# A change to a kernel

A Trainium2 kernel in Tile. Each change is traced through the code before it is run; then its result is given, and at the end why.

## The inputs

From the reference program:

~~~python
D_MODEL = 1024
BATCH = 1
SEQ = 512
DEPTH = 1
DEC_BATCH = 8
DEC_SEQ = 8
PAST_LEN = 4096
PAGE_SIZE = 128
SSM_INNER = D_MODEL
SSM_HEAD_DIM = 64
SSM_HEADS = SSM_INNER // SSM_HEAD_DIM
SSM_GROUPS = 2
SSM_STATE = 128
SSM_CONV = 4
SSM_CHUNK = 64
SSM_CONV_DIM = SSM_INNER + 2 * SSM_GROUPS * SSM_STATE
ML_HEADS = 4
ML_V_DIM = D_MODEL // ML_HEADS
ML_QK_DIM = ML_V_DIM // 2
ML_INNER = ML_HEADS * ML_V_DIM
ML_QK_WIDTH = ML_HEADS * ML_QK_DIM
ML_CHUNK = 64
MIX_WIDTH = SSM_INNER + ML_INNER
IN_WIDTH = SSM_INNER + SSM_CONV_DIM + SSM_HEADS + 2 * ML_QK_WIDTH + ML_INNER + 2 * ML_HEADS + ML_INNER
N_MEM = 256
X_HEADS = 4
X_HEAD_DIM = D_MODEL // X_HEADS
X_WIDTH = X_HEADS * X_HEAD_DIM
FFN_HIDDEN = ((8 * D_MODEL + 3 * 256 - 1) // (3 * 256)) * 256
EPS = 1e-6
kernel_name = 'hymba_ssd_mlstm_memxattn_step'
~~~

The reference program's inputs, by name, type and shape:

~~~text
x_prompt: float32 [1, 512, 1024]
x_sample: float32 [8, 8, 1024]
mem_prompt: float32 [1, 256, 1024]
state_ssm: float32 [1, 8, 16, 64, 128]
state_conv: float32 [1, 8, 3, 1536]
state_mlstm_c: float32 [1, 8, 4, 128, 256]
state_mlstm_n: float32 [1, 8, 4, 128]
state_mlstm_m: float32 [1, 8, 4]
cache_mem_k: float32 [1, 8, 256, 4, 256]
cache_mem_v: float32 [1, 8, 256, 4, 256]
g_pre_mix: float32 [1, 1024]
w_in: float32 [1, 1024, 5656]
conv_w: float32 [1, 4, 1536]
conv_b: float32 [1, 1536]
dt_bias: float32 [1, 16]
a_log: float32 [1, 16]
d_skip: float32 [1, 16]
g_ssm_out: float32 [1, 1024]
b_igate: float32 [1, 4]
b_fgate: float32 [1, 4]
g_mlstm_out: float32 [1, 1024]
w_out: float32 [1, 2048, 1024]
g_post_mix: float32 [1, 1024]
g_mem: float32 [1, 1024]
w_mem_k: float32 [1, 1024, 1024]
w_mem_v: float32 [1, 1024, 1024]
g_pre_x: float32 [1, 1024]
w_xq: float32 [1, 1024, 1024]
w_xo: float32 [1, 1024, 1024]
g_post_x: float32 [1, 1024]
g_pre_ffn: float32 [1, 1024]
w_gate: float32 [1, 1024, 2816]
w_up: float32 [1, 1024, 2816]
w_down: float32 [1, 2816, 1024]
g_post_ffn: float32 [1, 1024]
~~~

## The kernel

This version passes the check below. Parts that the changes do not touch are left out, as marked.

~~~python
from contextlib import ExitStack
import ml_dtypes
import numpy as np
import concourse.bacc as bacc
import concourse.bass as bass
import concourse.tile as tile
from concourse import mybir
from concourse.bass_utils import run_bass_kernel_spmd
F32 = mybir.dt.float32
F32R = mybir.dt.float32r
BF16 = mybir.dt.bfloat16
AF = mybir.ActivationFunctionType
# ... lines 13 to 15 left out
P = 128
# ... lines 17 to 93 left out
def build(nc, tc, ctx, I, O):
    V, A, G, S, TE = nc.vector, nc.scalar, nc.gpsimd, nc.sync, nc.tensor
    mm = TE.matmul
    cp = ctx.enter_context(tc.tile_pool(name="const", bufs=1))
    wp = ctx.enter_context(tc.tile_pool(name="weights", bufs=1))
# ... lines 99 to 102 left out
    spb = ExitStack()
# ... lines 104 to 131 left out
    def hi_lo(pool=None):
        hi = (pool or wp).tile([P, 1024], F32R, name="whi", tag="whi", bufs=NWX if pool else 3)
        if pool:
            pool.tile([P, 32], F32, name="shift", tag="shift")
        return hi, (pool or wp).tile([P, 1024], F32R, name="wlo", tag="wlo", bufs=NWX if pool else 3)
    def split_w(src, n=1024, cut=CUT, acc=False, pool=None, to=None, raw=None, piece=None, behind=None, after=None):
        if raw is None:
            raw = wp.tile([P, 1024], F32, name="raw", tag="raw", bufs=2)
        loads.append(S.dma_start(raw[:, :n], src))
        if to:
            with tc.issue_after(after.ins) if after else ExitStack():
                A.copy(to[0], raw[:, :n])
            with tc.issue_after(behind.ins) if behind else ExitStack():
                for a in range(0, n, piece or n):
                    b = a + (piece or n)
                    wlows.append(V.tensor_tensor(to[1][:, a:b], raw[:, a:b], to[0][:, a:b].bitcast(F32), op=ALU.subtract))
            return to
        hi, lo = hi_lo(pool)
        casts.append(A.copy(hi[:, :n], raw[:, :n]))
        for e, a, b in ((V, 0, cut), (G, cut, n)):
# ... lines 152 to 154 left out
            elif b > a:
                e.tensor_tensor(lo[:, a:b], raw[:, a:b], hi[:, a:b].bitcast(F32), op=ALU.subtract)
        return hi, lo
    def split(hi, lo, src, eng=None, cast=None):
        c = (cast or A.copy)(hi, src)
        (eng or V).tensor_tensor(lo, src, hi.bitcast(F32), op=ALU.subtract)
        return c
    products = []
    def gemm(ps, units, xh, xl, t0, n, k0=0, k1=None, order=None, late=0):
        tiles = [(hi[:, j * P:(j + 1) * P], lo[:, j * P:(j + 1) * P]) for hi, lo, nk in units for j in range(nk)]
        order = order or range(len(tiles))
        for i, k in list(enumerate(order))[k0:k1]:
# ... lines 167 to 182 left out
    def rstd_cols(ssq, chunks, name, d=1024.0, alloc=None):
        nch = len(chunks)
        ps = (alloc or BP)("ps_ss")
        for j in range(nch):
            for i, t_ in enumerate(ssq):
# ... lines 188 to 190 left out
    def turn_sums(ps, c0, ssq, chunks, out):
        for c, (t0, _) in enumerate(chunks):
# ... lines 193 to 214 left out
        V.tensor_tensor(a, y, y, op=ALU.mult)
        V.scalar_tensor_tensor(a, a, -0.5, v, op0=ALU.mult, op1=ALU.mult)
        rops.append(V.scalar_tensor_tensor(r, a, 1.5, y, op0=ALU.add, op1=ALU.mult))
        return r
    def rstd_rows(rc, chunks, out, alloc=None, copy=None):
        for c0 in range(0, len(chunks), 3):
# ... lines 221 to 224 left out
            for j, (t0, n) in enumerate(part):
# ... lines 226 to 232 left out
    def add_sq(pool, ssq, src, j, w=T, eng=None, t0=0, q=None):
# ... lines 234 to 240 left out
    def load_mem(hl, raw):
        for k in range(KT):
            A.activation(hl[:, 0, k, :], raw[:, k, :], AF.Copy, scale=PAR("g_mem", k))
            V.scalar_tensor_tensor(hl[:, 1, k, :], raw[:, k, :], PAR("g_mem", k), hl[:, 0, k, :].bitcast(F32),
                                   op0=ALU.mult, op1=ALU.subtract)
    stv = ExitStack()
# ... lines 247 to 262 left out
    st = ExitStack()
# ... lines 264 to 267 left out
    for _ in range(NWARM):
        mm(psw[:, 0:256], wz[:, 0:128], wz, start=True, stop=True, skip_group_check=True)
    S.dma_start(par, I["par"])
    wl = [wp.tile([P, 1024], F32R, name="wlo", tag="wlo", bufs=3) for _ in range(2)]
    RT = {k: wp.tile([P, 3], F32, name=k + "_r", tag=k + "_r") for k in ("px0", "p30", "px1", "p31")}
    wi = [(wp.tile([P, 1024], F32R, name="whi", tag="whi", bufs=3), lo) for lo in wl]
    raws = [wp.tile([P, 1024], F32, name="raw", tag="raw", bufs=2) for _ in range(2)]
    for k in range(KT):
# ... lines 276 to 287 left out
        for t0, n in ([(0, T)] if k else HALVES):
            ts_ = slice(t0, t0 + n)
            uhk = A.activation(uh[:, k, ts_], xraw[:, k, ts_], AF.Copy, scale=PAR("g_pre", k))
            ulk = V.scalar_tensor_tensor(ul[:, k, ts_], xraw[:, k, ts_], PAR("g_pre", k), uh[:, k, ts_].bitcast(F32),
                                         op0=ALU.mult, op1=ALU.subtract)
        if k % 2 == 0:
            for i in range(2):
                with tc.issue_after(uhk.ins), tc.issue_after(ulk.ins):
                    split(wi[i][0][:, c], wi[i][1][:, c], raws[i][:, c], cast=None if k or i else lambda *_: None)
# ... lines 297 to 299 left out
    ps0 = [[GP("ps_in")[:, :n] for _, n in HALVES], [GP("ps_in")[:, :256], MP("ps_in")[:, :320]]]
# ... lines 301 to 308 left out
    with tc.issue_after(uhk.ins), tc.issue_after(ulk.ins):
        w2 = split_w(I["win"][3], cut=1024, raw=sp.tile([P, 1024], F32, name="raw2"))
# ... lines 311 to 315 left out
    ps0.append([MP("ps_in")[:, :n] for _, n in HALVES])
    gemm(ps0[2][0], [(*w2, KT)], U, UL, 0, 256)
    stop = gemm(ps0[2][1], [(*w2, KT)], U, UL, 256, 320, 0, NSS)
    with tc.issue_after(stop.ins), tc.high_priority(offset=300):
# ... lines 320 to 331 left out
    with tc.issue_after(stop.ins), tc.high_priority(offset=300):
# ... lines 333 to 336 left out
    def fetch(i, cut=CUT):
        with tc.issue_after(pows[0].ins), tc.issue_after(rops[0].ins):
            with ExitStack() as after:
# ... lines 340 to 342 left out
    def in_tile(i, evac, cut=CUT):
# ... lines 344 to 349 left out
        else:
# ... lines 351 to 355 left out
            with tc.issue_after(behind[i].ins) if i in behind else ExitStack():
# ... lines 357 to 359 left out
    V.tensor_scalar(ghalf, ghalf, 0.5, None, op0=ALU.mult)
    stb = ExitStack()
# ... lines 362 to 368 left out
    stgp = ExitStack()
# ... lines 370 to 376 left out
    def gate_tile():
# ... lines 378 to 380 left out
        h3, l3 = [w.rearrange("p (k c) -> p k c", c=P) for w in (hi, lo)]
        V.tensor_copy(h3[:, :, 64:104], l3[:, :, 0:40])
# ... lines 383 to 393 left out
    st = ExitStack()
# ... lines 395 to 399 left out
    def conv_tile(j, dst):
# ... lines 401 to 408 left out
        with ExitStack() as after:
# ... lines 410 to 456 left out
    V.tensor_scalar(pl, e1, L1P[9], None, op0=ALU.mult)
    for k in range(8, -1, -1):
        V.scalar_tensor_tensor(pl, pl, L1P[k], e1, op0=ALU.add, op1=ALU.mult)
    V.scalar_tensor_tensor(pl, x36, 0.0, pl, op0=ALU.max, op1=ALU.add)
# ... lines 461 to 463 left out
    V.tensor_tensor_scan(cum, rmask, la, 0.0, op0=ALU.mult, op1=ALU.add)
    r4 = slice(32, 36)
    r1 = row("r1", 100)
    with tc.issue_after(pows[0].ins):
        G.memset(r1, 0.0)
    A.copy(r1[0:16, :], cum[0:16, :])
    A.copy(r1[32:48, :], pl[0:16, :])
    i2, mrw, mp = row("i2"), row("mrw", tag="xg"), row("mp", tag="pl")
    l2, gpr = row("l2", tag="e1"), row("gpr", tag="rmask")
    G.tensor_copy(l2[r4, :], la[r4, :])
    G.memset(l2[r4, TP:T:8], NEG)
# ... lines 475 to 478 left out
    V.tensor_tensor_scan(mrw[r4, :], l2[r4, :], i2[r4, :], 0.0, op0=ALU.add, op1=ALU.max)
# ... lines 480 to 484 left out
    V.tensor_tensor(sx[r4, :], cum[r4, :], mrw[r4, :], op=ALU.subtract)
    sx_done = V.tensor_tensor(sx[r4, :], sx[r4, :], mp[r4, :], op=ALU.add)
    V.tensor_tensor(gpr[r4, :], ig[r4, :], cum[r4, :], op=ALU.subtract)
    V.tensor_tensor(gpr[r4, :], gpr[r4, :], mp[r4, :], op=ALU.subtract)
    r2 = row("r2", 4, tag="i2")
    A.copy(r1[64:68, :], gpr[r4, :])
    A.copy(r1[96:100, :], sx[r4, :])
    A.copy(r2, mrw[r4, :])
    V.tensor_copy(cdup, cum[0:16, TP:T].unsqueeze(1).to_broadcast([16, 2, TS]))
    A.copy(mrow, r2[:, TP:T])
    btt, d1t = row("btt", 48, BF16, tag="ig"), row("d1t", 48, tag="e1")
    for st_, src, n in ((cumst, cum[0:16, :], 16), (sxst, sx[r4, :], 4)):
# ... lines 497 to 501 left out
        with tc.issue_after(sx_done.ins):
            V.tensor_tensor(d1, src, bt, op=ALU.subtract)
        V.tensor_copy(bt, d1)
        A.copy(st_[32:32 + n, :], bt)
        V.tensor_tensor(d1, d1, bt, op=ALU.subtract)
        A.copy(st_[64:64 + n, :], d1)
    with tc.issue_after(products[140].ins), tc.high_priority(offset=1000):
        psc = MP("ps_ct")
        for c in range(4):
            TE.transpose(psc[:, c * 104:c * 104 + 100], r1[:, c * P:(c + 1) * P], ident[0:100, 0:100])
            TE.transpose(psc[:, c * 104 + 100:c * 104 + 104], r2[:, c * P:(c + 1) * P], ident[0:4, 0:4])
        A.copy(CT[:, 0:4, :], psc[:, 0:416].rearrange("p (c k) -> p c k", c=4))
        psc = MP("ps_ct2")
        TE.transpose(psc[:TS, 0:100], r1[:, TP:T], ident[0:100, 0:100])
        TE.transpose(psc[:TS, 100:104], r2[:, TP:T], ident[0:4, 0:4])
# ... lines 517 to 520 left out
        V.tensor_tensor(wend[:, 0:4, :], en[:, :, 0:16], CT[:, 0:4, 0:16], op=ALU.subtract)
# ... lines 522 to 526 left out
        V.tensor_tensor(wend[:TS, 4, :], pse[:TS, 0:16], CT[:TS, 4, 0:16], op=ALU.subtract)
# ... lines 528 to 535 left out
    S.dma_start(O["mo"][:, 0:1], r2[:, 511:512])
    S.dma_start(O["mo"][:, 1:9], r2[:, 519:576:8])
    stgp.close()
    y = xs
    st = ExitStack()
# ... lines 541 to 617 left out
    def stacks(pool, a, b, hb, nb=1):
# ... lines 619 to 624 left out
        V.tensor_tensor(sa_[l, :], a[r, :], sa_[r, :].bitcast(F32), op=ALU.subtract)
        A.copy(sb_[r, :], b[r, :])
        V.tensor_tensor(sb_[o, :], b[r, :], sb_[r, :].bitcast(F32), op=ALU.subtract)
        A.copy(sb_[l, :], b[r, :])
        return sa_, sb_
    st2 = ExitStack()
# ... lines 631 to 658 left out
    for g in range(2):
# ... lines 660 to 666 left out
        V.tensor_tensor(lm, pb3[:TS], CT[:TS, 4, 8 * g:8 * g + 8].unsqueeze(2).to_broadcast([TS, 8, TS]), op=ALU.subtract)
# ... lines 668 to 687 left out
    for b in range(4):
        hns = [sd.tile([P, 16, 64], F32, name="h0", tag="t4", bufs=4) for _ in range(2)]
# ... lines 690 to 697 left out
        for hb in range(2):
# ... lines 699 to 701 left out
            with tc.issue_after(mults[7].ins) if b == 2 else ExitStack():
# ... lines 703 to 728 left out
    def gemm_tok(src, xh_, xl_, chunks, evac, cut=CUT, units=None):
        units = units or [split_w(src[:, i, :], cut=cut) for i in range(2)]
        ps = GP("ps_v")
        for c, (t0, n) in enumerate(chunks):
# ... lines 733 to 742 left out
    def values(g):
        units, banks = {}, {}
        def unit(u):
            units[u] = split_w(I["wv"][g][:, u, :], cut=1024)
# ... lines 747 to 752 left out
        def products(u, c, first, last):
# ... lines 754 to 770 left out
            if n == TS:
                o = vts[:TS, 2 * g:2 * g + 2, 0:256]
                with tc.issue_after(exps[13].ins) if g else ExitStack():
# ... lines 774 to 778 left out
        for u in range(4):
            with tc.issue_after(added[0].ins) if g == 0 and u < 2 else ExitStack():
# ... lines 781 to 793 left out
    st = ExitStack()
    mp_ = st.enter_context(tc.tile_pool(name="mlp", bufs=1, reuse_waits="tile"))
    def head_norm(num, ex, n4, pool, jk):
        ss = pool.tile([P, n4], F32, name="hn_ss", tag="hn_ss", bufs=2)
        for c in range(n4):
            A.activation(jk, num[:, c, 0:256], AF.Square, accum_out=ss[:, c:c + 1])
        d = pool.tile([P, n4], F32, name="hn_d", tag="hn_d", bufs=2)
        den = num[:, :, 256:257].rearrange("p c o -> p (c o)")
        V.scalar_tensor_tensor(d, den, -1.0, den, op0=ALU.mult, op1=ALU.max)
        V.tensor_tensor(d, d, ex, op=ALU.max)
        V.reciprocal(d, d)
        v = pool.tile([P, n4], F32, name="hn_v", tag="hn_v", bufs=2)
        yy = pool.tile([P, n4], F32, name="hn_y", tag="hn_y", bufs=2)
        a = pool.tile([P, n4], F32, name="hn_a", tag="hn_a", bufs=2)
        V.tensor_tensor(v, d, d, op=ALU.mult)
        V.tensor_tensor(v, v, ss, op=ALU.mult)
        V.tensor_scalar(v, v, 1.0 / 256.0, EPS, op0=ALU.mult, op1=ALU.add)
        G.tensor_tensor(yy, v, C32("nhalf")[:, :n4], op=ALU.pow)
        V.tensor_tensor(a, yy, yy, op=ALU.mult)
        V.scalar_tensor_tensor(a, a, -0.5, v, op0=ALU.mult, op1=ALU.mult)
        V.scalar_tensor_tensor(a, a, 1.5, yy, op0=ALU.add, op1=ALU.mult)
        V.tensor_tensor(a, a, d, op=ALU.mult)
        return a
    for h in range(4):
        q, k = qk[:, h, :], qk[:, 4 + h, :]
        psb = MP("ps_d")
        mm(psb, sel[:68, h:h + 1].to_broadcast([68, P]), sxst[:, 0:TP], start=True, stop=True)
        qs = mp_.tile([P, 384], F32, name="qs", tag="qs", bufs=2)
        A.activation(qs, psb[:, P:TP], AF.Exp)
        G.tensor_tensor(qs, qs, q[:, P:TP], op=ALU.mult)
        dm = mp_.tile([P, 512], F32, name="dm", tag="dm", bufs=2)
        for c in range(4):
            V.scalar_tensor_tensor(dm[:, c * P:(c + 1) * P], psb[:, c * P:(c + 1) * P], CT[:, c, 64 + h:65 + h],
                                   C16("maskp"), op0=ALU.add, op1=ALU.add)
        A.activation(dm, dm, AF.Exp)
        pss = MP("ps_s")
        for c in range(4):
            mm(pss[:, c * P:(c + 1) * P], k[:, c * P:(c + 1) * P], q[:, c * P:(c + 1) * P], start=True, stop=True,
               skip_group_check=True)
        V.tensor_tensor(dm, dm, pss, op=ALU.mult)
        psk = MP("ps_k")
        for c in range(4):
            TE.transpose(psk[:, c * P:(c + 1) * P], k[:, c * P:(c + 1) * P], ident)
        kw = mp_.tile([P, 4, P], F32, name="kw", tag="kw", bufs=2)
        V.tensor_tensor(kw, psk.rearrange("p (c k) -> p c k", c=4), wendm[:, 0:4, h:h + 1].to_broadcast([P, 4, P]),
                        op=ALU.mult)
        num = mp_.tile([P, 4, 257], F32, name="num", tag="num", bufs=2)
        for c in range(4):
            psn = MP("ps_n")
            mm(psn[:, 0:257], dm[:, c * P:(c + 1) * P], vt[c][:, h, 0:257], start=True, stop=c == 0)
            if c:
                mm(psn[:, 0:257], qs[:, (c - 1) * P:c * P], cprev[:, 0:257], start=False, stop=True)
            V.tensor_copy(num[:, c, :], psn[:, 0:257])
            psc = MP("ps_c")
            mm(psc[:, 0:257], kw[:, c, :], vt[c][:, h, 0:257], start=True, stop=True)
            cn = mp_.tile([P, 258], F32, name="cst_", tag="cst_", bufs=4)
            if c == 0:
                A.copy(cn[:, 0:257], psc[:, 0:257])
            else:
                V.scalar_tensor_tensor(cn[:, 0:257], cprev[:, 0:257], scalem[:, c, h:h + 1], psc[:, 0:257],
                                       op0=ALU.mult, op1=ALU.add)
            cprev = cn
        f = head_norm(num, expnm[:, :, h:h + 1].rearrange("p c o -> p (c o)"), 4, mp_,
# ... lines 857 to 863 stand in the diff
                ht = TE.transpose(pst[:, c * P:(c + 1) * P], num[:, c, dv * P:(dv + 1) * P], ident)
            htc = A.copy(qk[:, 4 * dv + h, 0:TP], pst)
    st2 = ExitStack()
    ms = st2.enter_context(tc.tile_pool(name="mls", bufs=1, side="right", reuse_waits="tile"))
    psb = BP("ps_ds")
    pb3 = psb[:, 0:256].rearrange("p (h t) -> p h t", h=4)
    for h in range(4):
        mm(psb[:, h * TS:(h + 1) * TS], sel[:68, h:h + 1].to_broadcast([68, P]), sxst[:, TP:T], start=h == 0, stop=h == 3,
           skip_group_check=True)
    es = vt4_[:, 4128:4384].rearrange("p (h t) -> p h t", h=4)
    A.activation(es, pb3, AF.Exp)
    masks4 = C16("masks")[:TS, :].unsqueeze(1).to_broadcast([TS, 4, TS])
    ds_ = ms.tile([TS, 4, TS], F32, name="ds_")
    V.tensor_tensor(ds_, pb3[:TS], CT[:TS, 4, 64:68].unsqueeze(2).to_broadcast([TS, 4, TS]), op=ALU.add)
    G.tensor_tensor(ds_, ds_, masks4, op=ALU.add)
    A.activation(ds_, ds_, AF.Exp)
    pss = BP("ps_ss")
    for h in range(4):
        mm(pss[:TS, h * TS:(h + 1) * TS], qk[:, 4 + h, TP:T], qk[:, h, TP:T], start=True, stop=True, skip_group_check=True)
    V.tensor_tensor(ds_, ds_, pss[:TS, 0:256].rearrange("p (h t) -> p h t", h=4), op=ALU.mult)
    qpad = ms.tile([P, 4, NB, 32], F32, name="qpad")
    G.memset(qpad, 0.0)
    for b in range(NB):
        G.tensor_tensor(qpad[:, :, b, (b % 4) * 8:(b % 4) * 8 + 8], qk[:, 0:4, TP + 8 * b:TP + 8 * b + 8],
                        es[:, :, 8 * b:8 * b + 8], op=ALU.mult)
    psk = BP("ps_ks")
    for h in range(4):
        TE.transpose(psk[:TS, h * P:(h + 1) * P], qk[:, 4 + h, TP:T], ident)
    kws = ms.tile([TS, 4, P], F32, name="kws")
    V.tensor_tensor(kws, psk[:TS, :].rearrange("p (h k) -> p h k", h=4),
                    wendm[:TS, 4, :].unsqueeze(2).to_broadcast([TS, 4, P]), op=ALU.mult)
    for hb in range(2):
        r = slice(32 * hb, 32 * hb + 32)
        kst, vst = stacks(ms, kws.rearrange("p h k -> p (h k)"), vts.rearrange("p h k -> p (h k)"), hb)
        psn = BP("ps_nh")
        for h in range(4):
            mm(psn[32 * h:32 * h + 32, 0:257], ds_[r, h, r], vt[4][r, h, 0:257], start=True, stop=False,
               tile_position=(32 * hb, 32 * h), skip_group_check=True)
        for b in range(4):
            bb = 4 * hb + b
            c0 = ms.tile([P, 4, 258], F32, name="c0", tag="t4", bufs=4)
            S.dma_start(c0, I["c0"][bb])
            for h in range(4):
                mm(psn[32 * h:32 * h + 32, 0:257], qpad[:, h, bb, :], c0[:, h, 0:257], start=False, stop=b == 3,
                   skip_group_check=True)
            km = ms.tile([96, 512], F32R, name="km", tag="km", bufs=1)
            A.activation(km, kst.bitcast(F32), AF.Copy, scale=C32("bmask")[:96, b:b + 1])
            cn = c0
            for h in range(4):
                ps = BP("ps_cu")
                mm(ps[:, 0:258], km[:, h * P:(h + 1) * P], vst[:, h * 258:(h + 1) * 258], start=True, stop=True)
                V.scalar_tensor_tensor(cn[:, h, :], c0[:, h, :], es[:, h, 8 * bb + 7:8 * bb + 8], ps[:, 0:258],
                                       op0=ALU.mult, op1=ALU.add)
            S.dma_start(O["cs"][bb], cn)
        num = ms.tile([P, 1, 257], F32, name="nums", tag="nums", bufs=1)
        V.tensor_copy(num[:, 0, :], psn[:, 0:257])
        m4 = ms.tile([4, 4, 32], F32, name="m4t", tag="m4t", bufs=1)
        V.tensor_tensor(m4, C32("m4")[:4, :].rearrange("p (h t) -> p h t", h=4),
                        mrow[:, r].unsqueeze(1).to_broadcast([4, 4, 32]), op=ALU.mult)
        psx = BP("ps_mx")
        mm(psx[:, 0:1], m4.rearrange("p h t -> p (h t)"), ones[:4, :], start=True, stop=True)
        ex = ms.tile([P, 1], F32, name="exs", tag="exs", bufs=2)
        A.activation(ex, psx[:, 0:1], AF.Exp, scale=-1.0)
        hn = ms.tile([P, 256], F32, name="hns", tag="hns", bufs=1)
        f = head_norm(num, ex, 1, ms, hn)
        V.tensor_scalar(hn, num[:, 0, 0:256], f, None, op0=ALU.mult)
        pst = BP("ps_hts")
        for dv in range(2):
            TE.transpose(pst[:, dv * P:(dv + 1) * P], hn[:, dv * P:(dv + 1) * P], ident)
        A.copy(qk[:, :, TP + 32 * hb:TP + 32 * hb + 32], pst[:, 0:256].rearrange("p (d t) -> p d t", d=8))
    st2.close()
    st.close()
    def tmp():
        return zp.tile([P, 512], F32, name="tmp", tag="tmp", bufs=2)
    def z_evac(j):
        def ev(t0, n, ps):
            t = tmp()[:, 0:n]
            with tc.issue_after(mults[15].ins) if t0 and j == 0 else ExitStack():
                V.tensor_tensor(ps, ps, rxb[:, t0:t0 + n], op=ALU.mult)
            A.activation(t, ps, AF.Tanh, scale=0.5)
            V.scalar_tensor_tensor(t, t, 1.0, ps, op0=ALU.add, op1=ALU.mult)
            yj = y[:, j, t0:t0 + n]
            V.scalar_tensor_tensor(yj, t, 0.5, yj, op0=ALU.mult, op1=ALU.mult)
            add_sq(None, ssqg[j // 4], yj, j % 4, n, t0=t0, q=t)
        return ev
    behind[21] = inner[6]
    split_behind.update({22: (mults[13],), 23: (exps[13], mults[13]), 24: (exps[15], mults[15])})
    ssqg = [zp.tile([P, 640], F32, name="ssqg%d" % g) for g in range(2)]
    for g in range(2):
        G.memset(ssqg[g][:, T:640], 1.0)
    for j in range(8):
        in_tile(21 + j, z_evac(j), CUT if j else 1024)
    big0 = ctx.enter_context(tc.tile_pool(name="big0", bufs=1, side="right", reuse_waits="tile"))
    def SL0(name, dt=F32R):
        return big0.tile([P, KT, T], dt, name=name, tag="s0", bufs=1)
    mixs_h = SL0("mixs_h")
    big0.tile([P, 16], F32, name="shift", tag="shift")
    mixs_l = SL(2, "mixs_l", F32R)
    sos = ExitStack()
    wo = sos.enter_context(tc.tile_pool(name="mixsums", bufs=1, side="right", reuse_waits="tile"))
    tmh, tml = [[wo.tile([P, 4, 288], F32R, name=k + str(m), tag=k + str(m)) for m in range(4)] for k in ("tmh", "tml")]
    ES = [slice(t0, t0 + n) for t0, n in EHALVES]
    (M11, M12), (M21, M22) = [[y[:, 4 * k:4 * k + 4, c] for c in ES] for k in range(2)]
    gn_rc = {}
    def gn_stats(g):
        gn_rc[g] = ssqg[g], turned_cols(ssqg[g], CHUNKS, "rg%d" % g, 512.0, GP)
    def gn_apply(g):
        rb, rc = gn_rc[g]
        rb = rb[:, 0:T]
        rstd_rows(rc, CHUNKS, rb, GP)
        for j in range(4 * g, 4 * g + 4):
# ... lines 975 to 982 stand in the diff
    ogs = zp.tile([P, KT, TS], F32, name="ogs")
    def og_evac(j):
        def ev(t0, n, ps):
            t = tmp()[:, 0:n]
            V.tensor_tensor(t, ps, rxb[:, t0:t0 + n], op=ALU.mult)
            A.activation(t, t, AF.Tanh, scale=0.5)
            hm = qk[:, 4 * (j % 2) + j // 2, t0:t0 + 256]
            V.scalar_tensor_tensor(hm, t[:, 0:256], 1.0, hm, op0=ALU.add, op1=ALU.mult)
            if t0:
                G.tensor_copy(ogs[:, j, :], t[:, 256:320])
        return ev
    GN = {0: lambda: gn_stats(0), 1: lambda: gn_stats(1), 2: lambda: gn_apply(0), 4: lambda: gn_apply(1)}
    for j in range(8):
        in_tile(29 + j, og_evac(j))
        if j in GN:
            GN[j]()
    mixed_sums((0, M11, M12, M11), (2, M12, M22, M12), (1, M22, M22, M11), (3, M21, M21, M22))
    def mixm_parts(js, p_):
        for j in js:
            hm = qk[:, 4 * (j % 2) + j // 2, 0:TP]
            with tc.issue_after(p_.cast.ins):
                A.activation(mixm_h[:, j, 0:TP], hm, AF.Copy, scale=ghalf[:, j:j + 1])
            with tc.issue_after(p_.low.ins):
                V.scalar_tensor_tensor(mixm_l[:, j, 0:TP], hm, ghalf[:, j:j + 1], mixm_h[:, j, 0:TP].bitcast(F32),
                                       op0=ALU.mult, op1=ALU.subtract)
    def mixm_samples():
        o4 = ogs.rearrange("p (h d) t -> p h d t", d=2)
        for d in range(2):
            V.scalar_tensor_tensor(o4[:, :, d], o4[:, :, d], 1.0, qk[:, 4 * d:4 * d + 4, TP:T], op0=ALU.add, op1=ALU.mult)
        V.tensor_tensor(ogs, ogs, ghalf.unsqueeze(2).to_broadcast([P, KT, TS]), op=ALU.mult)
        split(mixm_h[:, :, TP:T], mixm_l[:, :, TP:T], ogs)
    mixm_samples()
    stv.close()
    svs = ExitStack()
    wv = svs.enter_context(tc.tile_pool(name="mixweights", bufs=1, reuse_waits="tile"))
    f = SL(5, "f_mix")
    evs = []
    def k4(t_):
        return t_.rearrange("p (k c) -> p k c", c=P)
    HA, HB, HALL = slice(0, 512), slice(512, 1024), slice(0, 1024)
    m11, m21, m22 = [[[t_[:, 4 * k + m, c] for m in range(4)] for t_ in (mixs_h, mixs_l)]
                     for k, c in ((0, ES[0]), (1, ES[0]), (1, ES[1]))]
    tm = [[[t_[m][:, k, :] for k in range(4)] for t_ in (tmh, tml)] for m in range(4)]
    class Mixed:
        def __init__(s, j):
            s.j, s.side = j, j // 2 % 2
            src = [I["wout"][j + k, 0] for k in range(2)]
            s.r1 = wp.tile([P, 1024], F32, name="raw", tag="raw", bufs=2)
            s.r2 = wv.tile([P, 1024], F32, name="rawm", tag="rawm", bufs=2)
# ... lines 1032 to 1047 stand in the diff
            V.tensor_tensor(s.r2[:, HA], s.r1[:, HA], s.r2[:, HA], op=ALU.subtract)
            V.tensor_tensor(d4, s.r1[:, HB], sm[:, HA], op=ALU.subtract)
            A.copy(h3, s.r2)
            V.tensor_tensor(ls, k4(s.r2[:, HA]), k4(h3[:, HA]).bitcast(F32), op=ALU.subtract)
            s.cast = A.copy(h4, k4(d4))
            s.low = V.tensor_tensor(k4(l3[:, HB]), k4(d4), h4.bitcast(F32), op=ALU.subtract)
            s.w = [(k4(h1[:, HA]), k4(l1[:, HA])), (k4(h1[:, HB]), k4(l1[:, HB])), (k4(h2[:, HA]), k4(l2[:, HA])),
                   (k4(h2[:, HB]), k4(l2[:, HB])), (k4(h3[:, HA]), ls), (k4(h3[:, HB]), k4(l3[:, HA])), (h4, k4(l3[:, HB]))]
        def bank(s):
            return (MP if s.side else GP)("ps_o")[:, :288]
        def mul(s, ps, w, b, start=True):
            fh, fl = s.w[w]
            for k in range(4):
                mm(ps, fh[:, k, :], b[0][k], start=start and k == 0, stop=False, skip_group_check=True)
                mm(ps, fh[:, k, :], b[1][k], start=False, stop=False, skip_group_check=True)
                m = mm(ps, fl[:, k, :], b[0][k], start=False, stop=k == 3, skip_group_check=True)
            return m
        def put(s, a, i, ps, first):
            o = f[:, s.j + a, ES[i]]
            if first:
                evs.append(A.copy(o, ps))
            else:
                V.tensor_tensor(o, o, ps, op=ALU.add)
        def early(s):
            s.x, y_ = s.bank(), s.bank()
            with tc.issue_after(whole.ins) if s.j == 2 else ExitStack():
                s.mul(s.x, 0, m11)
            s.put(0, 0, s.x, True)
            s.mul(y_, 1, m21)
            s.put(0, 0, y_, False)
        def mid(s):
            s.mul(s.x, 2, tm[1], False)
            s.put(0, 1, s.x, True)
            s.z = s.bank()
            s.mul(s.z, 3, tm[0])
            s.mul(s.x, 4, tm[2], False)
            s.put(1, 1, s.x, True)
            s.put(1, 1, s.z, False)
        def late(s):
            s.mul(s.x, 5, tm[3], False)
            s.put(1, 0, s.x, True)
            s.mul(s.z, 6, m22, False)
            s.put(0, 1, s.z, False)
    PRE = [("xo", 0), ("xo", 1), ("g", 0), ("u", 0), ("g", 1), ("u", 1), ("g", 2), ("u", 2)]
    pre = dr.tile([P, len(PRE), 1024], F32, name="pre")
    ahead, turns = [], list(range(len(PRE)))
    def ahead_src(n):
        k, j = PRE[n]
# ... lines 1096 to 1102 stand in the diff
        with tc.issue_after(p_.cast.ins):
            A.activation(t_, t_.bitcast(F32), AF.Copy, scale=-1.0)
        G.dma_start(t_, ahead_src(n_), accum_op=ALU.add)
    def store_ahead(n_, t_, p_):
        with tc.issue_after(p_.low.ins):
            S.dma_start(pre[:, n_, :], t_.bitcast(F32))
    def presplit(n, left):
        while len(ahead) > left:
            n_, t_ = ahead.pop(0)
            h_ = at.tile([P, 1024], F32R, name="preh", tag="prh", bufs=1)
            with tc.issue_after(evs[-1].ins):
                A.copy(h_, t_)
            V.tensor_tensor(t_, t_, h_.bitcast(F32), op=ALU.subtract)
            G.dma_start(pre[:, n_, :], t_)
        for _ in range(n):
            n_ = turns.pop(0)
            t_ = at.tile([P, 1024], F32, name="prel", tag=("pr", "prl", "mv")[n_ % 3], bufs=1)
            G.dma_start(t_, ahead_src(n_))
            ahead.append((n_, t_))
    def out1(j):
        with tc.issue_after(ht.ins) if j == 0 else ExitStack():
# ... lines 1124 to 1130 stand in the diff
        pair_ = Mixed(j)
        pair_.early()
        if before:
# ... lines 1134 to 1143 stand in the diff
    sos.close()
    phs = ExitStack()
    ph = phs.enter_context(tc.tile_pool(name="rows", bufs=1, side="right", reuse_waits="tile"))
    spb.close()
    pn.append(ctx.enter_context(tc.tile_pool(name="pn", bufs=1, space=PSUM, reuse_waits="tile")))
    def ssq_tile(name):
        ssq = ph.tile([P, 640], F32, name=name, tag="ssq", bufs=2)
        G.memset(ssq[:, T:640], 1.0)
        return ssq
    def post_rstd(i, ssq, rb, name):
        return rstd_rows(turned_cols(ssq, HCHUNKS[i], name, alloc=B0), HCHUNKS[i], rb, B0)
    def post_add(i, f, x, rb, js=range(8), pool=True):
        t0, n = HALVES[i]
        c = slice(t0, t0 + n)
        for j in js:
            e = G if pool and j % 3 == 1 else V
            e.tensor_tensor(f[:, j, c], f[:, j, c], rb[:, c], op=ALU.mult)
            e.tensor_tensor(x[:, j, c], x[:, j, c], f[:, j, c], op=ALU.add)
    def pre_parts(i, x, h_, l_, gain, js=range(8)):
        t0, n = HALVES[i]
        c = slice(t0, t0 + n)
        for j in js:
            A.activation(h_[:, j, c], x[:, j, c], AF.Copy, scale=PAR(gain, j))
            V.scalar_tensor_tensor(l_[:, j, c], x[:, j, c], PAR(gain, j), h_[:, j, c].bitcast(F32),
                                   op0=ALU.mult, op1=ALU.subtract)
    def pre_sums(i, x, ssq, js=range(8)):
        t0, n = HALVES[i]
        for j in js:
            add_sq(ph, ssq, x[:, j, t0:t0 + n], j, n, t0=t0)
    def pre_stats(i, x, ssq, rb, name):
        pre_sums(i, x, ssq)
        rc = turned_cols(ssq, HCHUNKS[i], name, alloc=B1)
        rstd_rows(rc, HCHUNKS[i], rb, B1)
        return rc
    def rb_tile(name):
        return ph.tile([P, T], F32, name=name, tag="rb", bufs=2)
    recent = {}
    def weights(key, src, n=1024, pool=None, cut=CUT, acc=False):
        for kept in recent.values():
            for k, w in kept:
                if k == key:
                    return w
        kept = recent.setdefault(pool, [])
        kept.append((key, split_w(src, n, cut, acc, pool)))
        if len(kept) > (NWX if pool else 3):
            kept.pop(0)
        return kept[-1][1]
    st = ExitStack()
    at = st.enter_context(tc.tile_pool(name="attn", bufs=1, reuse_waits="tile"))
    memh = at.tile([P, 2, KT, 256], F32R, name="memhl")
    mem1 = SL(1, "memraw", F32, (P, 4608))
    memraw = mem1[:, 0:2048].rearrange("p (k t) -> p k t", t=256)
# ... lines 1196 to 1202 stand in the diff
            S.dma_start(memraw[:, k2, :], I["memT"][:, k2, :])
    def memory(ks):
        for k in ks:
            A.activation(memh[:, 0, k, :], memraw[:, k, :], AF.Copy, scale=PAR("g_mem", k))
            V.scalar_tensor_tensor(memh[:, 1, k, :], memraw[:, k, :], PAR("g_mem", k), memh[:, 0, k, :].bitcast(F32),
                                   op0=ALU.mult, op1=ALU.subtract)
            add_sq(ph, ssqm, memraw[:, k, :], k, 256)
    rmem = {}
    def memory_norm():
        rmem[0] = turned_cols(ssqm, CHUNKS[:2], "rmem", alloc=B1)
        rstd_rows(rmem[0], CHUNKS[:2], rmem_b, B1)
    def o2_evac(j):
        def ev(t0, n, ps):
            fj = f[:, j, t0:t0 + n]
            V.tensor_tensor(fj, fj, ps, op=ALU.add)
            add_sq(ph, ssq, fj, j, n, t0=t0)
            evs.append(A.activation(fj, fj, AF.Copy, scale=PAR("g_pmix", j)))
        return ev
    def out2(j, i):
        return gemm2([(*weights(("o", j), I["wout"][j, 1], cut=1024), KT)], act(mixm_h), act(mixm_l), o2_evac(j), "ps_o2", [i])
    x = SL(1, "x1")
    S.dma_start(x[:, 0:4, :], I["xT"][:, 0:4, :])
    S.dma_start(x[:, 4:8, :], I["xT"][:, 4:8, :])
    u2h = SL(3, "u2h", F32R)
    u2l = SL(4, "u2l", F32R)
    rb, rb2 = rb_tile("po_rb"), rb_tile("p2_rb")
    ssq2 = ssq_tile("ssq2")
    wmh, wml = SL0("wmh").rearrange("p k t -> p (k t)"), SL(2, "wml", F32R).rearrange("p k t -> p (k t)")
    wm = [(wmh[:, 16 + 1024 * i:1040 + 1024 * i], wml[:, 48 + 1024 * i:1072 + 1024 * i]) for i in range(4)]
    def wm_split(i):
        with tc.issue_after(loads[-1].ins):
            loads.append(S.dma_start(spare[i % 2], I["wmk"][6 + i] if i < 2 else I["wmv"][3][:, i - 2, :]))
        split(*wm[i], spare[i % 2])
    def chain2(i, js):
        for j in js:
            post_add(i, f, x, rb, [j], False)
            pre_parts(i, x, u2h, u2l, "g_prex", [j])
# ... lines 1240 to 1246 stand in the diff
    for j in range(4, 8):
        out2(j, 1)
    m = out2(7, 0)
    with tc.issue_after(m.ins):
        rc = turned_cols(ssq, HCHUNKS[1], "po1", alloc=B0)
    m = out2(6, 0)
    with tc.issue_after(m.ins):
        rstd_rows(rc, HCHUNKS[1], rb, B0)
    chain2(1, range(0, 4))
    out2(5, 0)
    chain2(1, range(4, 8))
    out2(4, 0)
    rc2 = {}
    s5 = SL(5, "kva", F32, (P, 4608))
    steps = iter(())
    def sample_step(m):
        with tc.issue_after(m.ins):
            next(steps, None)
    def mem_act(i):
        return lambda k, t0, n: memh[:, i, k, t0:t0 + n]
    def mem_key(h, ws=None):
        mk = at.tile([P, 2, 2, 256], F32R, name="mk", tag="mk", bufs=1)
        mo = at.tile([P, 2, 256], F32, name="mko", tag="mo", bufs=2)
        for kk in range(2):
            ps = GP("ps_mk")[:, 0:256]
            m = gemm(ps, [(*(ws[kk] if ws else split_w(I["wmk"][2 * h + kk])), KT)], mem_act(0), mem_act(1), 0, 256)
            if kk == 0:
                sample_step(m)
            V.tensor_tensor(mo[:, kk, :], ps, rmem_b, op=ALU.mult)
            split(mk[:, 0, kk, :], mk[:, 1, kk, :], mo[:, kk, :], None if ws else G)
        S.dma_start(O["mk"][:, 2 * h:2 * h + 2, :], mo)
        return (mk, m) if ws else mk
    def mem_value(h, ws=None):
        mv = at.tile([P, 2, 2, 256], F32R, name="mv", tag="mv", bufs=1)
        mo = at.tile([P, 2, 256], F32, name="mvo", tag="mo", bufs=2)
        def ev(_, ps):
            for c in range(2):
                A.activation(mo[:, c, :], ps[:, c * 256:(c + 1) * 256], AF.Copy, scale=rmem[0][:, c:c + 1])
            split(mv[:, 0], mv[:, 1], mo)
            S.dma_start(O["mv"][:, :, h * 256:(h + 1) * 256], mo)
        if not ws:
            with tc.issue_after(turned[-1].ins) if len(turned) > 1 else ExitStack():
                ws = [split_w(I["wmv"][h][:, i, :]) for i in range(2)]
        m = gemm_tok(I["wmv"][h], mem_act(0), mem_act(1), CHUNKS[:2], ev, units=ws)
        return mv, m
    qh = SL0("qh")
    ql = SL(2, "ql", F32R)
    qsm = at.tile([P, 8, TS], F32, name="qsm")
    def xq(j, i):
        return gemm2([(*weights(("xq", j), I["wxq"][j], cut=1024 if i else CUT), KT)], act(u2h), act(u2l), q_evac(j), "ps_xq", [i])
    def q_evac(j):
        def ev(t0, n, ps):
            c = slice(t0, t0 + 256)
            A.copy(qh[:, j, c], ps[:, 0:256])
            V.tensor_tensor(ql[:, j, c], ps[:, 0:256], qh[:, j, c].bitcast(F32), op=ALU.subtract)
# ... lines 1302 to 1354 left out
    kxs = ExitStack()
# ... lines 1356 to 1359 left out
        t_ = kv[turn[0] % len(kv)].rearrange("p (h m) -> p h m", h=4)
# ... lines 1361 to 1388 left out
        V.reduce_max(mx, pr, axis=AX.X)
# ... lines 1390 to 1392 left out
        V.tensor_scalar(pr, pr, sm, None, op0=ALU.mult)
# ... lines 1394 to 1397 left out
    def attn_samples_v(hb):
# ... lines 1399 to 1408 left out
        V.tensor_tensor(ol4, p4, oh4.bitcast(F32), op=ALU.subtract)
# ... lines 1410 to 1453 left out
    wxs = ExitStack()
# ... lines 1455 to 1494 left out
    for j in range(8):
        step = xo(j, 0, wx if 3 < j < 7 else None)
        if j < 3:
            step(0, KT - 2)
            with tc.issue_after(ends[-1].ins) if j else ExitStack():
# ... lines 1500 to 1504 left out
        elif j == 4:
# ... lines 1506 to 1512 left out
    def load(key, src):
        W[key] = wp.tile([P, 1024], F32, name="raw", tag="raw", bufs=2)
        S.dma_start(W[key], src)
    def cast(key, src, low, pool=None):
# ... lines 1517 to 1527 left out
    def low3(u):
        hi, lo = w3[:, 2 * u, :], w3[:, 2 * u + 1, :]
        V.tensor_tensor(lo, W["gu"[u], 3], hi.bitcast(F32), op=ALU.subtract)
# ... lines 1531 to 1547 left out
        V.tensor_tensor(a, y, y, op=ALU.mult)
        V.scalar_tensor_tensor(a, a, -0.5, v, op0=ALU.mult, op1=ALU.mult)
        V.scalar_tensor_tensor(r, a, 1.5, y, op0=ALU.add, op1=ALU.mult)
        R[name] = r
    def root_rows(name, i, alloc):
        ps = alloc("ps_rb")
        for c, (t0, n) in enumerate(ECHUNKS[i]):
# ... lines 1555 to 1567 left out
        V.tensor_tensor(c, c, o, op=ALU.add)
# ... lines 1569 to 1578 left out
    def low(i, j):
        V.tensor_tensor(u3l[:, j, E[i]], f[:, j, E[i]], u3h[:, j, E[i]].bitcast(F32), op=ALU.subtract)
    def input_norms(i, b):
        for q, p in enumerate((0, 0.45, 0.9, 1.58)):
# ... lines 1583 to 1600 left out
    for n_, j in enumerate(XO1):
# ... lines 1602 to 1626 left out
    def half_tile(*ms):
        p, n = ms[0][0], len(ms)
        for k in range(KT):
            for m, (_, u, j, i) in enumerate(ms):
# ... lines 1631 to 1645 left out
    for n_, (key, p) in enumerate(order):
        src = I[{"xo": "wxo", "g": "wgate", "u": "wup"}[key[0]]][key[1]]
# ... lines 1648 to 1654 left out
    def minus(out, a, b):
        V.tensor_tensor(out, a, b, op=ALU.subtract)
# ... lines 1657 to 1664 left out
    def lows(n_, src):
        hi, lo = parts(n_)
        tsum[n_] = [[t_[:, m, :] for m in range(4)] for t_ in (hi, lo)]
        V.tensor_tensor(lo, src, hi.bitcast(F32), op=ALU.subtract)
# ... lines 1669 to 1673 left out
    for n_, p, q, src in ((3, 17.95, 18.8, B12), (4, 18.85, 19.25, B21), (1, 21.05, 21.45, B11), (2, 21.5, 22.3, B22)):
# ... lines 1675 to 1681 left out
    class Seven:
        behind = ()
        def weights_of(s, src1, src2, side, low=(None, None)):
            s.n, s.side, s.src1, s.src2, s.made = src1.shape[-1] // 2, side, src1, src2, low
            s.LA, s.LB, s.all = slice(0, s.n), slice(s.n, 2 * s.n), slice(0, 2 * s.n)
            s.r1 = wp.tile([P, 1024], F32, name="raw", tag="raw", bufs=2)
            S.dma_start(s.r1[:, s.all], src1)
        def load(s):
            s.h4, s.ls = [t_[:, 0:s.n // P, 288 + P * s.side:416 + P * s.side] for t_ in (u3h, u3l)]
            s.r2 = fp.tile([P, 1024], F32, name="rawx", tag="rawx", bufs=2)
            S.dma_start(s.r2[:, s.all], s.src2)
            if not few:
                few.extend(fp.tile([P, 3], F32, name="pf1" + k) for k in "_v _y _a _r".split())
            s.l1 = fp.tile([P, 1024], F32R, name="wacc", tag="wacc", bufs=2)
            with ExitStack() as after:
                for t_ in s.behind:
                    after.enter_context(tc.issue_after(t_.ins))
                s.low(s.l1[:, s.all], s.r1[:, s.all], s.src1, s.made[0])
        def low(s, out, raw, src, made):
            if made is not None:
                G.dma_start(out, made)
            else:
                A.activation(out, raw, AF.Copy, scale=-1.0)
                G.dma_start(out, src, accum_op=ALU.add)
        def high1(s):
            s.h1 = wp.tile([P, 1024], F32R, name="whi", tag="whi", bufs=3)
            s.c1 = A.copy(s.h1[:, s.all], s.r1[:, s.all])
        def sums(s):
            V.tensor_tensor(sw[:, s.LB], s.r2[:, s.LA], s.r2[:, s.LB], op=ALU.add)
            V.tensor_tensor(sw[:, s.LA], sw[:, s.LB], s.r1[:, s.LA], op=ALU.subtract)
        def parts2(s):
            s.h2, s.l2 = [wp.tile([P, 1024], F32R, name=k, tag=k, bufs=3) for k in ("whi", "wlo")]
            for c in (s.LB, s.LA) if isinstance(s, Down) else [s.all]:
                A.copy(s.h2[:, c], sw[:, c])
            V.tensor_tensor(s.l2[:, s.all], sw[:, s.all], s.h2[:, s.all].bitcast(F32), op=ALU.subtract)
        def diffs(s):
            V.tensor_tensor(s.r2[:, s.LA], s.r1[:, s.LA], s.r2[:, s.LA], op=ALU.subtract)
            s.d4 = fp.tile([P, 512], F32, name="d4", tag="d4")
            V.tensor_tensor(s.d4[:, 0:s.n], s.r1[:, s.LB], sw[:, s.LA], op=ALU.subtract)
        def place3(s):
            s.h3, s.l3 = [wp.tile([P, 1024], F32R, name=k, tag=k, bufs=3) for k in ("whi", "wlo")]
            s.low(s.l3[:, s.LA], s.r2[:, s.LB], s.src2[:, s.LB], s.made[1])
        def parts3(s):
            A.copy(s.h3[:, s.all], s.r2[:, s.all])
            V.tensor_tensor(s.ls, K3(s.r2[:, s.LA]), K3(s.h3[:, s.LA]).bitcast(F32), op=ALU.subtract)
        def parts4(s):
            split(s.h4, K3(s.l3[:, s.LB]), K3(s.d4[:, 0:s.n]))
        def factor(s, w):
            if w == 6:
                return s.h4, K3(s.l3[:, s.LB])
# ... lines 1732 to 1791 left out
    class Hidden:
# ... lines 1793 to 1810 left out
        def sums(s, j):
            q, g = (j - 4) // 2 % 3, gates(j)
            for out, p, m in ((g[0][0], g[0][1], g[0][0]), (g[0][1], g[1][1], g[0][1]), (g[1][1], g[1][1], g[0][0]),
                              (g[1][0], g[1][0], g[1][1])):
                V.tensor_tensor(out, p, m, op=ALU.subtract)
# ... lines 1816 to 1859 left out
    def pair(j, up, store):
        def make():
            with tc.issue_after(pp[1].ev2.ins) if j == 6 and not up else ExitStack():
# ... lines 1863 to 1867 left out
    def down_chunk(nk, order, last, w_of, evac, n1):
# ... lines 1869 to 1873 left out
        for n_, (j, i) in enumerate(order[:3]):
# ... lines 1875 to 1877 left out
        for n_, (j, i) in enumerate(order):
# ... lines 1879 to 1898 left out
    with tc.manual_schedule(engines={TE.engine, A.engine, V.engine, G.engine, S.engine}):
        for p, _, fn in plan:
# ... lines 1901 to 1903 left out
        fp = ctx.enter_context(tc.tile_pool(name="ffn", bufs=1, reuse_waits="tile"))
# ... lines 1905 to 1907 left out
        tps = ExitStack()
        tp = tps.enter_context(tc.tile_pool(name="sums", bufs=1, side="right", reuse_waits="tile"))
        cc = tp.tile([P, 576], F32, name="cc", tag="cc")
        for p, _, fn in plan:
# ... lines 1912 to 1916 left out
    def w_first(j):
        if j not in firsts:
            with tc.issue_after(pp[0].ev3.ins) if j < 2 else ExitStack():
                raw = wp.tile([P, 1024], F32, name="raw", tag="raw", bufs=2)
                for k in (j, j + 1):
                    firsts[k] = split_w(I["wdown"][k, :, 0:512], 512, 512, raw=raw[:, 512 * (k - j):512 * (k - j) + 512])
# ... lines 1923 to 1933 left out
    for n_, j0 in enumerate((10, 16)):
# ... lines 1935 to 1947 left out
    def w_of(j):
        if j not in kept:
# ... lines 1950 to 1956 left out
            raw = fp.tile([P, 1024], F32, name="rawx", tag="rawx", bufs=2) if j % 2 else sw if j == 4 else None
            kept[j] = split_w(src, 768, 768, raw=raw, to=None if j > 4 else (wdh[:, j, :], wdl[:, j, :]),
# ... lines 1959 to 1963 left out
        V.tensor_tensor(fj, fj, ps, op=ALU.add)
# ... lines 1965 to 1972 left out
    def sums(name, terms, chunks, first, last):
        if first:
            tail["ss", name] = B0("ps_ss")
        for m, (t_, b) in enumerate(terms):
            for c, (t0, _) in enumerate(chunks):
# ... lines 1978 to 1995 left out
        V.tensor_tensor(a, y, v, op=ALU.mult)
        V.scalar_tensor_tensor(r, a, -0.5, y, op0=ALU.mult, op1=ALU.mult)
        V.scalar_tensor_tensor(r, r, 1.5, a, op0=ALU.add, op1=ALU.mult)
        tail[name] = r
    def root_rows1():
        tail["ps"] = ps = B0("ps_rb")
        for c, (t0, n) in enumerate(HCHUNKS[1]):
# ... lines 2003 to 2024 left out
        V.tensor_tensor(c, c, o, op=ALU.add)
# ... lines 2026 to 2036 left out
    for q, p in enumerate((2.95, 4.1, 5.1, 6.1)):
# ... lines 2038 to 2040 left out
    def token_rows(src, i, ps, js=range(4)):
# ... lines 2042 to 2046 left out
    def x_rows(i):
        if i % 2 == 0:
            xr.append(wp.tile([P, 2, 4, P], F32, name="raw", tag="raw", bufs=2))
# ... lines 2050 to 2058 left out
        V.scalar_tensor_tensor(o, ft[i], rc, o, op0=ALU.mult, op1=ALU.add)
# ... lines 2060 to 2063 left out
    def scaled():
# ... lines 2065 to 2080 left out
    at_(9.0, scaled)
# ... lines 2082 to 2085 left out
    with tc.manual_schedule(engines={TE.engine, A.engine, V.engine, G.engine, S.engine}):
        for _, _, fn in plan:
# ... lines 2088 to 2098 left out
def pack(inp):
# ... lines 2100 to 2130 left out
    out["wv"] = _halves(v)
# ... lines 2132 to 2171 left out
def kernel(**inputs):
# ... lines 2173 to 2176 left out
    with tile.TileContext(nc, **TCOPT) as tc:
        with ExitStack() as ctx:
# ... lines 2179 to 2181 left out
~~~

## The check

Each version is built for the chip and then run in the instruction-level simulator with its race detector on. The run must end, and the outputs must be finite and agree with the reference within bounds. A version can fail by a data race, a semaphore race, a deadlock, NaN or inf, wrong values, a read of memory that it has not written, or a refusal by the build. The simulator fills memory that was never written with NaN and refuses most reads of bytes that still belong to an earlier tile. Tile gives a tile its slot at its first write; tiles of one tag take their slots in the order in which the code first writes them, while other ready work may be reordered; a deadlock over slots is found when the kernel is built.

## Change 1, to the kernel above

~~~diff
--- before.py
+++ after.py
@@ -857,7 +857,7 @@
                       mp_.tile([P, 256], F32, name="hn_jk", tag="hn_jk", bufs=1))
         S.dma_start(O["cp"][:, h, :], cprev[:, 0:257])
         for c in range(4):
-            V.tensor_scalar(num[:, c, 0:256], num[:, c, 0:256], f[:, c:c + 1], None, op0=ALU.mult)
+            scaled = V.tensor_scalar(num[:, c, 0:256], num[:, c, 0:256], f[:, c:c + 1], None, op0=ALU.mult)
         for dv in range(2):
             pst = MP("ps_ht")
             for c in range(4):
@@ -975,8 +975,9 @@
             V.scalar_tensor_tensor(y[:, j, :], y[:, j, :], PAR("g_ssm", j), rb, op0=ALU.mult, op1=ALU.mult)
             split(mixs_h[:, j, :], mixs_l[:, j, :], y[:, j, :])
     def mixed_sums(*ops):
-        for m, o, p, q in ops:
-            V.tensor_tensor(o, p, q, op=ALU.subtract)
+        for n, (m, o, p, q) in enumerate(ops):
+            with tc.issue_after(scaled.ins) if n else ExitStack():
+                V.tensor_tensor(o, p, q, op=ALU.subtract)
             split(tmh[m], tml[m], o)
     mixm_h = SL(3, "mixm_h", F32R)
     mixm_l = SL(4, "mixm_l", F32R)
@@ -1032,16 +1033,17 @@
             for r, w in zip((s.r1, s.r2), src):
                 loads.append(S.dma_start(r, w))
             h1, h2, h3 = [wp.tile([P, 1024], F32R, name="whi", tag="whi", bufs=3) for _ in range(3)]
-            l2, l3 = [wp.tile([P, 1024], F32R, name="wlo", tag="wlo", bufs=3) for _ in range(2)]
-            l1 = wv.tile([P, 1024], F32R, name="waccm", tag="waccm", bufs=2)
+            l1, l2, l3 = [wp.tile([P, 1024], F32R, name="wlo", tag="wlo", bufs=3) for _ in range(3)]
             h4, ls = [t_[:, 0:4, 288 + P * s.side:416 + P * s.side] for t_ in (mixs_h, mixs_l)]
             sm = wv.tile([P, 1024], F32, name="swm", tag="swm")
             d4 = wv.tile([P, 512], F32, name="d4m", tag="d4m")
-            for out, raw, w in ((l1, s.r1, src[0]), (l3[:, HA], s.r2[:, HB], src[1][:, HB])):
+            def low_by_transfer(out, raw, w):
                 A.activation(out, raw, AF.Copy, scale=-1.0)
                 G.dma_start(out, w, accum_op=ALU.add)
             with tc.issue_after(evs[1].ins) if j == 2 else ExitStack():
                 A.copy(h1, s.r1)
+            V.tensor_tensor(l1, s.r1, h1.bitcast(F32), op=ALU.subtract)
+            low_by_transfer(l3[:, HA], s.r2[:, HB], src[1][:, HB])
             V.tensor_tensor(sm[:, HB], s.r2[:, HA], s.r2[:, HB], op=ALU.add)
             V.tensor_tensor(sm[:, HA], sm[:, HB], s.r1[:, HA], op=ALU.subtract)
             split(h2, l2, sm)
@@ -1096,7 +1098,7 @@
         return I[{"xo": "wxo", "g": "wgate", "u": "wup"}[k]][j]
     def raw_ahead():
         n_ = turns.pop(0)
-        t_ = wv.tile([P, 1024], F32R, name="prem", tag="prem")
+        t_ = wv.tile([P, 1024], F32R, name="prem", tag="prem", bufs=3)
         G.dma_start(t_, ahead_src(n_))
         return n_, t_
     def low_ahead(n_, t_, p_):
@@ -1124,7 +1126,7 @@
             return gemm2([(*split_w(I["wout"][j, 0], cut=1024), KT)], act(mixs_h), act(mixs_l),
                          lambda t0, n, ps: evs.append(A.copy(f[:, j, t0:t0 + n], ps)), "ps_o1")
     out1(0)
-    early_low = raw_ahead()
+    early_lows = [raw_ahead() for _ in range(3)]
     whole = out1(1)
     before = None
     for j in (2, 4, 6):
@@ -1134,10 +1136,9 @@
             before.late()
         pair_.mid()
         before = pair_
-        if j == 4:
-            low_ahead(*early_low, pair_)
-        elif j == 6:
-            store_ahead(*early_low, pair_)
+        low_ahead(*early_lows[j // 2 - 1], pair_)
+        if j > 2:
+            store_ahead(*early_lows[j // 2 - 2], pair_)
         mixm_parts(range(*{2: (0, 3), 4: (3, 6), 6: (6, 8)}[j]), pair_)
     before.late()
     svs.close()
@@ -1196,7 +1197,7 @@
     spare = [mem1[:, a:a + 1024] for a in (2048, 3072)]
     rmem_b = at.tile([P, 256], F32, name="rmem_b")
     ssqm, ssq = ssq_tile("ssqm"), ssq_tile("ssqo")
-    presplit(2, 0)
+    presplit(1, 0)
     for j in range(4):
         k2 = slice(2 * j, 2 * j + 2)
         with tc.issue_after(loads[-1].ins):
@@ -1240,7 +1241,9 @@
     for j in range(4):
         out2(j, 1)
         out2(j, 0)
-        presplit(min(len(turns), 2 if j else 1), 1 if j < 3 else 0)
+        presplit(min(len(turns), 1), 1 if j < 3 else 0)
+        if not j:
+            store_ahead(*early_lows[2], pair_)
         memory(range(2 * j, 2 * j + 2))
         wm_split(j)
     memory_norm()
~~~

### Trace

1. The diff, hunk by hunk.
   - The last `V.tensor_scalar` on `num` gets the name `scaled`.
   - `mixed_sums` puts its subtractions after the first behind `scaled` on VectorE.
   - `Mixed` takes `l1` from tag `wlo` (3 slots) instead of `waccm`. It computes `l1` by subtraction; `l3[:, HA]` keeps the accumulating transfer.
   - `prem` goes from 1 to 3 buffers.
   - One `early_low` becomes three `early_lows`.
   - Each pair calls `low_ahead`, and pairs 4 and 6 call `store_ahead`.
   - The first `presplit(2, 0)` becomes `presplit(1, 0)`.
   - In the `out2` loop `presplit` takes at most one index per trip, and trip 0 stores `early_lows[2]`.

2. Does `scaled` name an instruction when `mixed_sums` reads it? The printed call comes after the head loop, so it holds the h=3, c=3 instruction. The later `def scaled():` rebinds the name only after that call. The edge points backwards in the code and on VectorE alone, so it closes.

3. Is `l1` legal and right? `V.tensor_tensor(l1, s.r1, h1.bitcast(F32), op=ALU.subtract)` has SBUF operands of 1024 columns on 128 partitions. `h1` is written by `A.copy(h1, s.r1)` just before, and `s.r1` by its load. The value is raw minus high, the same one the accumulating transfer gave. The later reads of `s.r1` by `sm`, `s.r2` and `d4` come after and do not alter it. This closes.

4. Can three `wlo` tiles per pair deadlock? First writes come in the order l1, l3, l2.
   - For pair 4, the old l1 is last read in `early` of pair 2 (products 0 and 1), and the old l2 in `mid` (2 and 3). The old l3 is read in `late` (5 and 6).
   - New l1 and l3 can take the old l1 and l2 slots. New l2 waits for the old `late`.
   - TensorE order is new `early`, old `late`, new `mid`. New `early` reads only h1 and l1, and the old `late` reads no new factor. The sides alternate by `j // 2 % 2`, so the banks differ in pool.
   - New l2 is read only in new `mid`, after the old `late`. No cycle appears, and pair 6 repeats pair 4.

5. Space: `waccm` gave up 2 × 4096 bytes per partition, and `prem` gains 2 × 4096. The pool `mixweights` does not grow.

6. The early low tiles. `raw_ahead` pops n_ = 0, 1, 2.
   - j=2: `low_ahead(*early_lows[0], pair_)`.
   - j=4: `low_ahead` for index 1, and `store_ahead(*early_lows[4 // 2 - 2], pair_)` for index 0.
   - j=6: `low_ahead` for index 2, and the store of index 1.
   
   The negative copy, the accumulating transfer and the store touch one tile in sequence, so Tile's dependencies order them. `pre[:, 0]` and `pre[:, 1]` get written.

7. Where is index 2 stored? At trip 0 of the `out2` loop: `store_ahead(*early_lows[2], pair_)`. The tile belongs to `wv`, whose `svs.close()` came earlier. The pool `attn` has been opened since and may lie on the same bytes. Is a tile of `attn` written over it before this read? `memh` is first written by `memory(range(0, 2))`, after the store in code. `prel` tiles for indices 3 and 4 are written before it. The printed lines do not give their addresses, nor how a read through a closed pool is treated. This stays a risk, not a certain fault.

8. Now the count of `presplit`. `pre` has `len(PRE)` = 8 planes. A call first drains with `while len(ahead) > left`, and only then loads with `for _ in range(n)`. A plane is written only in the drain: `G.dma_start(pre[:, n_, :], t_)`.
   In the passing code:
   - `raw_ahead` takes 0, and `presplit(2, 0)` loads 1 and 2.
   - j=0 drains 1 and loads 3.
   - j=1 drains 2 and loads 4 and 5.
   - j=2 drains 3 and 4 and loads 6 and 7.
   - j=3 has n=0 and left=0, and drains 5, 6 and 7. All planes are written.

9. The same by hand after the change; `turns` starts at [3..7].
   - `presplit(1, 0)`: loads 3, ahead [3].
   - j=0, n=1, left=1: no drain, loads 4, ahead [3, 4].
   - j=1: drains 3, loads 5, ahead [4, 5].
   - j=2: drains 4, loads 6, ahead [5, 6].
   - j=3: `len(turns)` is 1, so n=1, left=0. It drains 5 and 6, then loads 7, ahead [7].
   
   The raw rows of index 7 sit in a `prl` tile, since 7 % 3 = 1. No printed call drains them.

10. Could a left-out call drain index 7? In the passing code both lists are empty after j=3. A later call with n above 0 would pop from an empty list, and one with n=0 would do nothing. No printed line shows one, and the old schedule needed none. So `pre[:, 7, :]`, the low part of `("u", 2)`, has no writer.

11. Is plane 7 read? `low` does `G.dma_start(out, made)` when `made` is given, and `out` becomes a low factor. The lines that would pass planes as `made` are left out. `PRE` lists index 7 as an up-projection tile, and the passing code splits and stores it. A plane is likely there to be fetched as a low factor. That fetch would take DRAM bytes that nothing wrote, which the simulator fills with NaN.

12. Tags of `prel`: 3 uses `pr`, 4 `prl`, 5 `mv`, 6 `pr`, 7 `prl`. Index 6 is loaded after 3 is drained, and 7 after 4 is drained. The rotation itself does not block.

13. Weighing. The VectorE subtraction, the `wlo` slots and the space close. The read of `early_lows[2]` after its pool closed is possible trouble. The missing plane follows from the call counts on every schedule. The forecast is a read of the never-written eighth plane of `pre`; NaN in later products would be its consequence.

Verdict before the run: it reads memory that it has not written, or goes out of bounds (chance of passing: 7 in 100).

### Result

The version produced NaN or inf.

~~~text
NonfiniteError: pre_4677 has 131072 nan elements, 100%
~~~

## Trying a fix

Steps 9 to 11 found it. The message's 131072 elements are 128 × 1024, one whole plane of `pre`, hence 100%; it names no plane, but only index 7 lacks a drain. One trip before the last must load two indices, so that trip 3 only drains.

~~~diff
--- before.py
+++ after.py
@@ -1242,5 +1242,5 @@
         out2(j, 1)
         out2(j, 0)
-        presplit(min(len(turns), 1), 1 if j < 3 else 0)
+        presplit(min(len(turns), 2 if j == 2 else 1), 1 if j < 3 else 0)
         if not j:
             store_ahead(*early_lows[2], pair_)
~~~

Trip 2 now drains 4 and loads 6 and 7, so trip 3 drains 5, 6 and 7, as in the passing kernel. Tags `pr` and `prl` are free then, since 3 and 4 are drained. Planes 0 to 2 come from the three early tiles. The main risk left is `early_lows[2]`, stored after `svs.close()` while `attn` may share its bytes. A pass is likelier. Chance of passing: 77 in 100.

The patched version passed the check.

The pass confirms that plane 7 gets a writer and that the store of `early_lows[2]` after `svs.close()` passes the simulator; the patched version was not run on a chip. The patch cures the fault and keeps the change, but trip 2 again loads two indices. "must load two indices" is too strong: `presplit(2, 0)` before the loop also makes the counts end empty. "only index 7 lacks a drain": 0 to 2 are not drained either, but stored.

## Why change 1 failed

The deciding rule is from the check above: memory that was never written is filled with NaN. Before the change, the first call took two indices and trip 2 loaded the last two, so the last trip had nothing to load and only drained. After it, the last trip drains 5 and 6 and only then loads index 7, which no later call drains.

A chip would be harmed too (not run). The lines that fetch the plane are left out, but the message reports NaN in `pre`; on a chip, whatever bytes lay in that DRAM plane would serve as the low part of `("u", 2)`.

The trace in hindsight. The cause was right, but the forecast class was wrong. Step 13 forecast "a read of the never-written eighth plane of `pre`" and made NaN only its consequence, whereas the check reported NaN itself. Step 11 already had the rule in "which the simulator fills with NaN".

Step 9 decided the cause. Its count, and step 8's for the old schedule, hold when recounted. Step 8's "A plane is written only in the drain" is too wide: `store_ahead` also writes planes, as step 6 says, but never plane 7.

Steps 10 and 11 rested on left-out lines for the absence of a later drain and for the read of plane 7. The size in the message and the pass of the patched version support both.

Step 7's doubt over `early_lows[2]` after `svs.close()` is settled for the simulator: the patched version keeps that store unchanged.

To carry over. When a change alters how many items the calls of a software-pipelined queue load or drain, or which producer serves an item, run the counts through the last call and check that the queue ends empty and that every slot that is read has a writer.
